# A change to a kernel

A Trainium2 kernel in raw Bass. Each change is traced through the code before it is run; then its result is given, and at the end why.

## The inputs

From the reference program:

~~~python
D_MODEL = 1024
BATCH = 1
SEQ = 2048
DEPTH = 1
DEC_BATCH = 8
DEC_SEQ = 8
PAST_LEN = 16384
PAGE_SIZE = 128
MIX_WIDTH = D_MODEL
CONV_WIDTH = MIX_WIDTH // 2
CONV_GROUPS = 8
CONV_K = 3
M_WIDTH = MIX_WIDTH - CONV_WIDTH
M_HEADS = 4
HEAD_DIM = M_WIDTH // M_HEADS
N_META = 16
CHUNK = 128
EPS = 1e-6
PROJ_SPLITS = [CONV_WIDTH, CONV_WIDTH, CONV_WIDTH, CONV_WIDTH,
               M_WIDTH, M_WIDTH, M_WIDTH, M_WIDTH, M_WIDTH,
               M_HEADS, M_HEADS]
PROJ_WIDTH = sum(PROJ_SPLITS)
kernel_name = 'hymba_conv_mlstm_decode_step'
_drawn_inputs = setup_inputs
def setup_inputs(seed: int = 0) -> dict:
    key = jax.random.key(seed)
    ks = jax.random.split(key, 16)
    f32 = jnp.float32
    return {
        'x_prompt': jax.random.normal(ks[0], (BATCH, SEQ, D_MODEL), f32),
        'x_sample': jax.random.normal(ks[1], (DEC_BATCH, DEC_SEQ, D_MODEL), f32),
        'state_conv': jax.random.normal(ks[2], (DEC_BATCH, CONV_K - 1, CONV_WIDTH), f32),
        'state_mlstm_c': 0.5 * jax.random.normal(ks[3], (DEC_BATCH, M_HEADS, HEAD_DIM, HEAD_DIM), f32),
        'state_mlstm_n': 0.5 * jax.random.normal(ks[4], (DEC_BATCH, M_HEADS, HEAD_DIM), f32),
        'state_mlstm_m': jax.random.normal(ks[5], (DEC_BATCH, M_HEADS), f32),
        'meta_tokens': jax.random.normal(ks[6], (N_META, D_MODEL), f32),
        'norm_gain': 1.0 + 0.05 * jax.random.normal(ks[7], (D_MODEL,), f32),
        'w_in': jax.random.normal(ks[8], (D_MODEL, PROJ_WIDTH), f32) * D_MODEL ** -0.5,
        'conv_w': jax.random.normal(ks[9], (CONV_K, CONV_WIDTH), f32) * CONV_K ** -0.5,
        'b_igate': 0.1 * jax.random.normal(ks[10], (M_HEADS,), f32),
        'b_fgate': jnp.linspace(3.0, 6.0, M_HEADS, dtype=f32) + 0.1 * jax.random.normal(ks[11], (M_HEADS,), f32),
        'mh_norm_gain': 1.0 + 0.05 * jax.random.normal(ks[12], (M_WIDTH,), f32),
        'w_out': jax.random.normal(ks[13], (MIX_WIDTH, D_MODEL), f32) * MIX_WIDTH ** -0.5,
        'final_norm_gain': 1.0 + 0.05 * jax.random.normal(ks[14], (D_MODEL,), f32),
    }
def setup_inputs(seed=0):
    import zlib
    import numpy as np
    out = dict(_drawn_inputs(seed))
    spreads = {}
    factors = {'meta_tokens': 2.695, 'mh_norm_gain': 5.424}
    for name, (base, spread) in spreads.items():
        noise = np.random.default_rng([zlib.crc32(name.encode()), seed]).standard_normal(out[name].shape)
        drawn = base * np.exp(spread * noise) if base else spread * noise
        out[name] = __import__('jax').numpy.asarray(drawn.astype(out[name].dtype))
    for name, factor in factors.items():
        out[name] = (out[name] * factor).astype(out[name].dtype)
    return out
~~~

## The kernel

This version passes the check below. Parts that the changes do not touch are left out, as marked.

~~~python
import concourse.bass as bass
from concourse import mybir
from contextlib import ExitStack
F32 = mybir.dt.float32
F16 = mybir.dt.float16
BF16 = mybir.dt.bfloat16
ALU = mybir.AluOpType
ACT = mybir.ActivationFunctionType
P = 128
D = 1024
KT = D // P
SEQ = 2048
# ... lines 13 to 15 left out
H = 4
CW = 512
NB, CH = 4, 4
BT = CH * P
# ... lines 20 to 24 left out
K, V, Q, GC, HC, GB, ZC, O, ZM = range(9)
NT = 9
TILE_COL = {GB: 0, GC: CW, HC: 2 * CW, ZC: 3 * CW, Q: 4 * CW, K: 5 * CW, V: 6 * CW, O: 7 * CW, ZM: 8 * CW}
IG_COL, FG_COL = 9 * CW, 9 * CW + H
GR = 32 + H
A_COL = 40
DV1 = P + 1
STATES_IN = DB * H + DB * 2 * H
STATES_OUT = STATES_IN + 3 * H
PARAMS = KT + 4 * H
STAGES = 3
XBUF = 3
SEGS = [(0, META)] + [(META + DS * i, DS) for i in range(DB)]
SAMPLE_ROUNDS = [(0, 3), (3, 6), (6, 8)]
UNITS = SEQ // (2 * P)
A11, A12, A22, S1, S2, S3, S4 = range(7)
YOPS = 7
B_T1, B_T2, B_T3, B_T4, B_21, B_22, B_11 = range(7)
SLAB_HIGH = {K: 0, V: 1, Q: 2, GC: 3, HC: 4, GB: 5, ZC: 6, O: 7}
SLAB_LOW = {t + 1: slab for t, slab in SLAB_HIGH.items() if t < O}
T0_PRO = 2 + 2 * CH
T1_PRO = 4
X_HALF = {HC: (3,), GB: (5,), ZC: (7,)}
# ... lines 48 to 54 stand in the diff
    for t in range(NT):
        names += [("mix", t)] if b == 0 else []
        names += {V: [] if first and b == 0 else ["hT"], Q: ["kT"]}.get(t, [])
        names += [("x", r) for r in X_HALF.get(t, ()) + X_END.get(t, ())] if first else []
    return names
def t1_uses(b, first):
    names = []
    for t in range(NT):
        names += {K: ["mix cols"] if b == 0 else [], Q: ["cols"]}.get(t, []) if first else []
        names += {Q: ["args"], GC: ["kv"], HC: ["score"], GB: ["num"], O: ["hT"]}.get(t, []) if b == 0 else []
        names += [("state", t - V)] if b == 1 and t in (V, Q, GC) else []
        names += {ZC: ["gates"], ZM: ["next cols"] if b == NB - 2 else []}.get(t, []) if first else []
    return names
def ordinal(uses, before, g, b, name, first):
    turn = sum(len(uses(x, False)) for x in range(NB))
    start = before + sum(len(uses(x, True)) for x in range(NB - 1))
    if first:
        return before + sum(len(uses(x, True)) for x in range(b)) + uses(b, True).index(name)
# ... lines 73 to 82 left out
def nth(g, b):
    return g * NB + b
class Order:
    def __init__(self, eng, sem, per_turn):
        self.eng, self.sem, self.per_turn, self.n, self.base, self.last = eng, sem, per_turn, 0, 0, None
    def did(self, instruction):
        instruction.then_inc(self.sem, 1)
        self.n += 1
        self.last = (self.sem, self.base + self.n)
    def mark(self, instruction, sem, value):
        self.last = (sem, value)
    def settle(self):
        if self.last:
            self.eng.wait_ge(*self.last)
# ... lines 97 to 101 left out
    def enter(self, g):
        self.settle()
        self.start, self.base, self.last = self.n, (g - 1) * self.per_turn, None
    def leave(self, turns):
        assert self.n - self.start == self.per_turn, (self.sem, self.n - self.start, self.per_turn)
        self.base, self.last = (turns - 1) * self.per_turn, None
def build(nc, x_prompt, x_sample, state_conv, state_c, state_n, state_m, meta, norm_gain, w_in, conv_w,
# ... lines 109 to 111 left out
    with ctx:
# ... lines 113 to 155 left out
        dp = sb("dp", [P, BT])
        eh = sb("eh", [P, BT])
        kw = sb("kw", [P, BT])
        u, gcs, yc = sb("u", [P, BT + 2]), sb("gcs", [P, BT]), sb("yc", [P, BT])
        tz, to = sb("tz", [P, BT]), sb("to", [P, BT])
        ysum = sb("ysum", [P, 2, 4, P])
        G, zs = (ysum[:, i, :, :].rearrange("p o t -> p (o t)") for i in range(2))
# ... lines 163 to 166 left out
        ysumst = sb("ysumst", [P, 2, 4, 2, P], F16)
# ... lines 168 to 190 left out
        yops = [[w_pair(Wh, Q), w_pair(Wl, Q), w_pair(Wh, HC), w_pair(Wl, HC)],
# ... lines 192 to 195 left out
        SMP = [T1, PB[0]]
# ... lines 197 to 228 left out
        y_sums, y_sums_high, y_sums_low, y_out_s = (
            sem(n) for n in ("y_sums", "y_sums_high", "y_sums_low", "y_out_s"))
# ... lines 231 to 257 left out
        def y_quarter(ap, m):
            return ap.rearrange("p (r m t) -> p r m t", r=2, m=2)[:, :, m, :]
# ... lines 260 to 274 left out
        def load_rows(queue, done, at, *parts):
            for src in parts:
# ... lines 277 to 363 left out
        def _(pool):
# ... lines 365 to 377 left out
            def x_power(unit):
                n = MIX if unit == 0 else P
                pool.wait_ge(x_sq, unit + 1)
                pool.tensor_scalar(msx[0:n, unit:unit + 1], ssx[0:n, unit:unit + 1], 1.0 / D, EPS, ALU.mult, ALU.add).then_inc(x_ms, 1)
# ... lines 382 to 405 left out
            step(pool.memset(rbm[:, :], 0.0))
            x_power(4)
            step(pool.memset(qm[:, :], 0.0))
            for at, n in SEGS[1:]:
                step(pool.affine_select(out=mixmask[:, at:at + n], in_=mixmask[:, at:at + n], compare_op=ALU.is_ge,
                                        fill=NEG, base=-at, pattern=[[0, n]], channel_multiplier=1))
            step(pool.memset(segind[:, :], 1.0))
            step(pool.affine_select(out=segind[:, :], in_=segind[:, :], compare_op=ALU.is_ge, fill=0.0, base=-META,
                                    pattern=[[-DS, DB]], channel_multiplier=1))
            pool.affine_select(out=segind[:, :], in_=segind[:, :], compare_op=ALU.is_ge, fill=0.0, base=META + DS - 1,
                               pattern=[[DS, DB]], channel_multiplier=-1).then_inc(const2, 1)
            pool.wait_ge(const2, 1)
            def store_y(g, b, part):
                done, out = ((yc_low, y_out_c), (ym_low, y_out_m))[part]
                pool.wait_ge(done, nth(g, b) + 1)
                ops = y_ops[2 * b:2 * b + 2, bass.ds(g, 1), :, :].rearrange("r g p e -> p (r g) e")
                src = yst[:, part, :, :, :].rearrange("p (r m) s t -> p r (m s t)", r=2)
                if part:
# ... lines 424 to 430 stand in the diff
            def output_sums(slab):
                pool.wait_ge(w_in_s[slab % STAGES], slab_loads(slab))
                if slab > 1:
                    pool.wait_ge(wo_low, slab - 1)
                raw, sums = w_raw(slab), wtmp[slab % 2]
                b11, b12, b21, b22 = raw[:, 0, 0, :], raw[:, 0, 1, :], raw[:, 1, 0, :], raw[:, 1, 1, :]
                for op, x, y in ((B_T1, b12, b11), (B_T2, b22, sums[:, B_T1, :]), (B_T3, b22, b12), (B_T4, b21, sums[:, B_T2, :])):
                    pool.tensor_tensor(sums[:, op, :], x, y, ALU.subtract).then_inc(wo_sums, 1)
                    pool.wait_ge(wo_sums, 4 * slab + op + 1)
            def store_mixed(g, part):
                done, out = ((mx_yc_low, mx_out_c), (mx_ym_low, mx_out_m))[part]
                pool.wait_ge(done, g + 1)
                dst = y_mid[bass.ds(g + H * part, 1), :, :, 0:MIX].rearrange("k p s t -> p (k s) t")
                pool.dma_start(dst, ystm[:, part, :, :]).then_inc(out, 16)
            def pool_block(g, b, first, following=None):
                if first:
                    x_power(1 + CH * (b + 1))
                if following == "output weights":
                    output_sums(0)
                if not (first and b == 0):
                    store_y(g if b else g - 1, b - 1 if b else NB - 1, 1)
# ... lines 452 to 457 stand in the diff
                if not (first and b == 0):
                    store_sums(g if b else g - 1, b - 1 if b else NB - 1)
                if b == 0:
                    pool.wait_ge(mx_ms, g + 1)
                    pool.tensor_tensor(hm[:, 4:5], hm[:, 3:4], halves[0:MIX, 0:1], ALU.pow).then_inc(mx_rs, 1)
                    store_mixed(g, 0)
                if b == 1:
                    pool.wait_ge(mx_states, g + 1)
                    dst = c_s[:, bass.ds(g, 1), :, :].rearrange("b h d v -> d (b h) v")
                    pool.dma_start(dst, cs[:, :, 0:P]).then_inc(cs_out, 16)
                if following == "output weights":
                    for slab in range(5, 7):
                        output_sums(slab)
                store_y(g, b, 0)
                if following == "output weights":
                    output_sums(7)
                pool.wait_ge(h_ms, nth(g, b) + 1)
                pool.tensor_tensor(hrs[:, :], hms[:, :], halves[:, :], ALU.pow).then_inc(h_rs, 1)
                if b == 0:
                    store_mixed(g, 1)
                if b == NB - 1:
                    pool.wait_ge(s_free, nth(g, b) * 3 + 3)
                    pool.dma_start(c_p[0, bass.ds(g, 1), :, :].rearrange("h d v -> d (h v)"), cn[:, 0:P]).then_inc(cn_out, 16)
            for b in range(NB - 1):
                pool_block(0, b, True)
            with pool.Fori(1, H) as g:
                pool_block(g - 1, NB - 1, False)
                for b in range(NB - 1):
# ... lines 486 to 491 stand in the diff
                pool.wait_ge(p1_copied, n + 1)
                z1, z2 = Z[n % 2]
                for part in (z1[:, BT:D], z2[:, BT:D], z2[:, 0:BT]):
                    pool.tensor_tensor(part, part, p1s[n % 2], ALU.add).then_inc(x_plus, 1)
            def b_power(tile, n):
                pool.wait_ge(b_ms, tile + 1)
                pool.tensor_tensor(rsx[0:n, tile:tile + 1], msx[0:n, tile:tile + 1], halves[0:n, 0:1], ALU.pow).then_inc(b_rs, 1)
            def store_unit(n):
                for m in (1, 0):
                    b_power(1 + 2 * n + 1 - m, P)
                for m in (1, 0) if n < UNITS - 1 else ():
                    pool.wait_ge(b_out, 1 + 2 * n + 1 - m + 1)
                    r0 = (2 * n + m) * P
                    pool.dma_start(y_prompt[0, r0:r0 + P, :], Z[n % 2][m]).then_inc(b_store[n % 2], 16)
            pool.wait_ge(finals, 1)
            pool.dma_start(m_p.rearrange("o h -> h o"), mst[:, NB * CH + 1:NB * CH + 2]).then_inc(out_sem, 16)
            pool.dma_start(m_s.rearrange("b h -> h b"), smn[:, :]).then_inc(out_sem, 16)
            b_power(0, DB * DS)
# ... lines 510 to 531 left out
        def _(pe):
            mm = nc.tensor.matmul
            def split_product(out, wh, wl, k0, k1, tok, n):
                for k in range(k0, k1):
# ... lines 536 to 538 left out
                    last = mm(out, wl[:, k, :], xh, start=False, stop=(k == KT - 1))
                return last
            def value_product(out, tok, n):
                for k in range(KT):
# ... lines 543 to 545 left out
                    last = mm(out, xl, Wh[:, V, k, :], start=False, stop=(k == KT - 1))
                return last
# ... lines 548 to 551 left out
            def x_round(unit, r, count):
# ... lines 553 to 560 left out
                for k in range(4):
                    last = nc.tensor.transpose(bank_[:, k * n:k * n + n], xs[unit % XBUF][0:n, (4 * r + k) * P:(4 * r + k + 1) * P],
                                               ident[0:n, 0:n])
                last.then_inc(t0_full, 1)
            def gates(rounds, tok, n, count):
                pe.wait_ge(x_low, rounds)
                use_t1(count)
                for k in range(KT):
                    mm(T1[:, 0:n], Wg[:, k, :], xTh[:, k, tok:tok + n], start=(k == 0), stop=False)
                    last = mm(T1[:, 0:n], Wg[:, k, :], xTl[:, k, tok:tok + n], start=False, stop=(k == KT - 1))
                last.then_inc(t1_full, 1)
# ... lines 572 to 580 left out
            def transposed(src, count):
                use_t0(count)
                for c in range(CH):
                    last = nc.tensor.transpose(T0[:, c * P:(c + 1) * P], src[:, c * P:(c + 1) * P], ident[:, :])
                last.then_inc(t0_full, 1)
            def chunk(g, b, c, first):
                n = nth(g, b)
# ... lines 588 to 599 left out
                mm(out, dp[:, c * P:(c + 1) * P], v1[:, c, :], start=True, stop=False)
                last = mm(out, eh[:, c * P:(c + 1) * P], cn[:, :], start=False, stop=True)
                if c == CH - 1:
                    last.then_inc(n_full, 1)
# ... lines 604 to 606 left out
            def at_half(g, b, t, first):
                n = nth(g, b)
# ... lines 609 to 627 left out
            def at_end(g, b, t, first):
                n = nth(g, b)
# ... lines 630 to 641 left out
                if t == GC:
# ... lines 643 to 645 left out
                    for c in range(CH):
                        cc = slice(c * P, (c + 1) * P)
                        last = mm(S[:, cc], kf[:, cc], qf[:, cc], start=True, stop=True)
                    last.then_inc(s_full, 1)
# ... lines 650 to 665 left out
            def mixed_end(g, b, t, first):
# ... lines 667 to 675 left out
                if t == HC:
# ... lines 677 to 692 left out
            def pe_block(g, b, first):
                for t in range(NT):
# ... lines 695 to 705 left out
                    if t == V:
                        for c in range(CH):
                            if c == CH // 2:
                                at_half(g, b, t, first)
                            last = value_product(out[:, c * P:(c + 1) * P], tok0(b) + c * P, P)
                        last.then_inc(tile_done, 1)
# ... lines 712 to 741 left out
            for h in range(2):
# ... lines 743 to 745 left out
                for k, i, op in terms:
                    mm(SMP[h][:, :], ysmp[:, k, :], w_operand(xTh, i, op), start=(k == 0 and op == B_11), stop=False)
                    last = mm(SMP[h][:, :], ysmp[:, k, :], w_operand(xTl, i, op), start=False, stop=(k == KT - 1))
                last.then_inc(smp_full, 1)
            pe.wait_ge(n_free, NB * H)
            transposed(eh, t0(H, 0, "hT", False) - t0_uses(0, False).index("hT"))
            def product(n, bank_, y_op, w_op, start):
                for i in range(H):
# ... lines 754 to 758 left out
                    last = mm(bank_[:, :], yl, wh, start=False, stop=(i == H - 1), skip_group_check=not start)
                last.then_inc(prod_done, 1)
# ... lines 761 to 770 left out
            for n in range(UNITS):
# ... lines 772 to 778 left out
                product(n, two, S2, B_T2, True)
                if n > 1:
                    pe.wait_ge(c12_out, n - 1)
                product(n, three, S1, B_T1, True)
# ... lines 783 to 785 left out
                product(n, two, S3, B_T3, False)
# ... lines 787 to 791 left out
                product(n, three, S4, B_22, False)
# ... lines 793 to 797 left out
        def _(act):
# ... lines 799 to 845 left out
            def mixed_start(g, b, t, first):
                count = t0(g, b, ("mix", t), first)
                src = T0[:, 0:MIX]
                if t in (HC, GB):
# ... lines 850 to 855 left out
                    mark(copy(v1m[:, 0:P], T0[0:MIX, 0:P], 1 / WS).then_inc(t0_free, 1), t0_free, count + 1)
                if t == Q:
                    act.wait_ge(mx_q, g)
                    mark(copy(qfm[:, :], src, 1 / WS).then_inc(t0_free, 1), t0_free, count + 1)
                if t == GC:
                    act.wait_ge(mx_gc_used, g)
                    mark(copy(gcm[:, :], src, 1 / WS).then_inc(t0_free, 1), t0_free, count + 1)
                if t == ZC:
                    act.wait_ge(mx_g, g)
                    mark(fn(tzm[:, :], src, ACT.Tanh, scale=0.5 / WS).then_inc(mx_tanh_zc, 1), mx_tanh_zc, g + 1)
                if t == O:
                    mark(fn(tom[:, :], src, ACT.Tanh, scale=0.5 / WS).then_inc(t0_free, 1), t0_free, count + 1)
                if t == ZM:
                    mark(fn(tzm[:, :], src, ACT.Tanh, scale=0.5 / WS).then_inc(mx_tanh_zm, 1), mx_tanh_zm, g + 1)
            def heads_high(g, b, count):
                n = nth(g, b)
                act.wait_ge(t0_free, count + 1)
                act.wait_ge(y_out_m, (n - 1) * 16)
# ... lines 874 to 880 stand in the diff
            def at_half(g, b, t, first):
                if first and b == 0:
                    for tile in SPLIT_AT_HALF.get(t, ()):
                        split_w(0, tile)
                if t == V and not (first and b == 0):
                    heads_high(g, b, t0(g, b, "hT", first))
                if t == GC and not (first and b == 0):
                    sums_high(g, b)
                if t == GC and b == 0:
                    act.wait_ge(t1_full, t1(g, b, "args", first) + 1)
                    did(fn(dpm[:, :], T1[0:MIX, 0:MIX], ACT.Exp))
                    mark(fn(ehm[:, :], T1[:, P:P + MIX], ACT.Exp).then_inc(t1_free, 1), t1_free, t1(g, b, "args", first) + 1)
                if first:
                    for r in X_HALF.get(t, ()):
                        x_high_part(1 + CH * (b + 1) + r // 2, r % 2, t0(g, b, ("x", r), first))
                    if b == 0 and t == K:
                        columns_part(0, 1, MIX, t1(g, b, "mix cols", first))
                    if t == Q:
# ... lines 899 to 901 left out
            def evacuate(g, b, t):
                n = nth(g, b)
                i, left = evacuations(g, b, t)
                src, free = PB[i][:, :], p_free[i]
                if t in (HC, GB):
# ... lines 907 to 909 left out
                    mark(copy(kf[:, :], src, SK / WS).then_inc(free, 1), free, left + 1)
                if t == V:
                    mark(copy(v1[:, :, 0:P], chunks(src), 1 / WS).then_inc(free, 1), free, left + 1)
                if t == Q:
                    act.wait_ge(q_scaled, n)
                    mark(copy(qf[:, :], src, 1 / WS).then_inc(free, 1), free, left + 1)
                if t == GC:
                    act.wait_ge(gc_used, n)
                    mark(copy(gcs[:, :], src, 1 / WS).then_inc(free, 1), free, left + 1)
                if t == ZC:
                    act.wait_ge(g_done, n)
                    mark(fn(tz[:, :], src, ACT.Tanh, scale=0.5 / WS).then_inc(tanh_zc, 1), tanh_zc, n + 1)
                if t == O:
                    mark(fn(to[:, :], src, ACT.Tanh, scale=0.5 / WS).then_inc(free, 1), free, left + 1)
                if t == ZM:
                    act.wait_ge(yc_ready, n + 1)
                    mark(fn(tz[:, :], src, ACT.Tanh, scale=0.5 / WS).then_inc(tanh_zm, 1), tanh_zm, n + 1)
            def at_end(g, b, t, first):
# ... lines 928 to 933 stand in the diff
                        act.wait_ge(full, value)
                        for c in range(CH):
                            cc = slice(c * P, (c + 1) * P)
                            last = fn(out[:, cc], src[:, cc], ACT.Exp, bias=sel[:, c, kind:kind + 1])
                            if c < CH - 1:
                                did(last)
                        mark(last.then_inc(free, 1), free, value)
                if t == GB and b == 0:
                    act.wait_ge(mx_rec, g + 1)
                    mark(fn(junk[0:MIX, 0:P], T1[0:MIX, 0:P], ACT.Square, scale=hm[:, 1:2], accum_out=hm[:, 2:3]).then_inc(mx_sq, 1), mx_sq, g + 1)
                if t == ZC:
                    act.wait_ge(yc_ready, n + 1)
                    act.wait_ge(y_out_c, n * 16)
                    mark(fn(yst[:, 0, :, 0, :], chunks(yc[:, :]), ACT.Copy).then_inc(yc_high, 1), yc_high, n + 1)
                    if b == 0:
                        act.wait_ge(mx_yc, g + 1)
                        act.wait_ge(mx_out_c, g * 16)
                        mark(fn(ystm[:, 0, 0, :], ycm[:, :], ACT.Copy).then_inc(mx_yc_high, 1), mx_yc_high, g + 1)
                if t == O:
                    act.wait_ge(rec_ready, n + 1)
                    for c in range(CH):
                        last = fn(junk[:, 0:P], N[c // 2][:, (c % 2) * DV1:(c % 2) * DV1 + P], ACT.Square,
                                  scale=rec[:, c:c + 1], accum_out=hss[:, c:c + 1])
                        if c < CH - 1:
                            did(last)
                    mark(last.then_inc(h_sq, 1), h_sq, n + 1)
# ... lines 960 to 985 left out
            def act_block(g, b, first, following):
# ... lines 987 to 992 left out
                for t in range(NT):
# ... lines 994 to 996 left out
                    if t in (HC, GB):
                        x_end(b, t, first)
                    evacuate(g, b, t)
                    if t not in (HC, GB):
                        x_end(b, t, first)
                    at_end(g, b, t, first)
                    if following == "weights":
                        act.wait_ge(tile_done, nth(g, b) * NT + (t + 1))
# ... lines 1005 to 1008 left out
                    if following == "output weights":
                        if t in (K, HC):
                            act.wait_ge(tile_done, nth(g, b) * NT + (K if t == K else V) + 1)
# ... lines 1012 to 1080 left out
        def _(dve):
            order = Order(dve, dve_step, DVE_TURN)
            did, mark = order.did, order.mark
            tt, ts, stt, scan, copy, reciprocal, memset = (order.after(op) for op in (
# ... lines 1085 to 1092 left out
            def x_low_part(i):
# ... lines 1094 to 1096 left out
                mark(tt(xTl[:, 4 * r:4 * r + 4, tok:tok + n], xtmp[i % 2][:, 0:4 * n].rearrange("p (k t) -> p k t", k=4),
                   xTh[:, 4 * r:4 * r + 4, tok:tok + n], ALU.subtract).then_inc(x_low, 1), x_low, i + 1)
            def x_gain(unit, r, count0):
                n, i = (MIX if unit == 0 else P), 2 * unit + r
                dve.wait_ge(t0_full, count0 + 1)
                mark(tt(xtmp[i % 2][:, 0:4 * n].rearrange("p (k t) -> p k t", k=4), x_bank(count0)[:, 0:4 * n].rearrange("p (k t) -> p k t", k=4),
                   wide(gain[:, 4 * r:4 * r + 4], n), ALU.mult).then_inc(t0_free, 1), t0_free, count0 + 1)
            def gate_abs(unit, n):
                dve.wait_ge(g_logits, unit + 1)
                count = GATE_COUNTS[unit]
                mark(stt(grow[:, 0:n], T1[64:64 + GR, 0:n], 1.0 / WS, grow[:, 0:n], ALU.mult, ALU.add).then_inc(t1_free, 1), t1_free, count + 1)
                f, t = grow[0:H, 0:n], gt[:, 0:n]
                mark(stt(t, f, -1.0, f, ALU.mult, ALU.min).then_inc(g_abs, 1), g_abs, unit + 1)
            def gate_scan(unit, tok, n):
# ... lines 1111 to 1113 left out
                did(stt(lf[:, 0:n], f, 0.0, t, ALU.min, ALU.subtract))
                if unit:
                    did(scan(bcum[:, :], restart[:, :], lf[:, :], 0.0, ALU.mult, ALU.add))
                else:
                    did(scan(bcum[:, 0:MIX], remix[:, :], lf[:, 0:MIX], 0.0, ALU.mult, ALU.add))
                did(copy(t, grow[32:GR, 0:n]))
                did(tt(a, t, bcum[:, 0:n], ALU.subtract))
                for c in range(CH if unit else 1):
# ... lines 1122 to 1125 left out
                    did(tt(mst[:, before + 1:before + 2], bcum[:, end:end + 1], mrow[:, end:end + 1], ALU.add))
            def gate_turn(unit, tok, n):
# ... lines 1128 to 1130 left out
                if unit == 0:
                    did(copy(t, a))
                    did(tt(samples(t)[:, :, 0], samples(t)[:, :, 0], sm0[:, :], ALU.max))
                    did(scan(mrow[:, META:MIX], forget[:, :], t[:, META:MIX], 0.0, ALU.add, ALU.max))
                else:
                    dve.wait_ge(t1_free, COLS_COUNTS[unit - 1] + 1)
                if unit:
# ... lines 1138 to 1140 left out
                    did(tt(chunks(trr[32:GR, :]), chunks(a), wide(ends, P), ALU.subtract))
                    did(tt(drl[:, k * H:2 * k * H].rearrange("p (c h) -> p c h", h=H), wide(before, H), each_head(k), ALU.mult))
                else:
                    k, before = DB, sm0[:, :]
                    did(ts(rows[96:96 + H, 0:META], mrow[:, 0:META], -1.0, None, ALU.mult))
                    did(tt(samples(rows[96:96 + H, :]), wide(before, DS), samples(mrow), ALU.subtract))
                    did(ts(trr[32:GR, 0:META], a[:, 0:META], mrow[:, META - 1:META], None, ALU.subtract))
                    did(tt(samples(trr[32:GR, :]), samples(a), wide(ends, DS), ALU.subtract))
                    did(copy(rows[64:64 + H, :], mrow[:, 0:n]))
                did(stt(trr[0:H, 0:n], bcum[:, 0:n], -1.0, mrow[:, 0:n], ALU.mult, ALU.subtract))
                did(tt(rl[:, 0:k], before, ends, ALU.subtract))
                if unit == 0:
                    did(tt(smn[:, :], samples(bcum)[:, :, DS - 1], ends, ALU.add))
                mark(tt(drl[:, 0:k * H].rearrange("p (c h) -> p c h", h=H), wide(rl[:, 0:k], H), each_head(k), ALU.mult)
                     .then_inc(rows_ready, 1), rows_ready, unit + 1)
            def gate_parts(tok):
                block_of, rest = slice(tok, tok + BT), lf[:, :]
                did(copy(mparts[0:H, block_of], mrow[:, :]))
                did(tt(rest, mrow[:, :], mparts[0:H, block_of], ALU.subtract))
                did(copy(mpart[:, :], rest))
                did(copy(mparts[32:GR, block_of], mpart[:, :]))
                did(tt(mparts[64:64 + H, block_of], rest, mpart[:, :], ALU.subtract))
            def each_head(segments):
                return selh[0:H, :].unsqueeze(1).broadcast_to([H, segments, H])
            def split_w(g, t):
                dve.wait_ge(w_high, g * NT + (t + 1))
                mark(stt(Wl[:, t, :, :], wst[t % STAGES][:, :, :], WS, Wh[:, t, :, :], ALU.mult, ALU.subtract).then_inc(w_low, 1), w_low, g * NT + (t + 1))
# ... lines 1168 to 1171 left out
            def conv(out, g, tap):
                did(ts(out, tap(0), cwt[:, bass.ds(g, 1), 0], None, ALU.mult))
                for j in (1, 2):
                    did(stt(out, tap(j), cwt[:, bass.ds(g, 1), j], out, ALU.mult, ALU.add))
            def mixed_start(g, b, t, first):
# ... lines 1177 to 1181 left out
                if t == HC:
# ... lines 1183 to 1193 left out
                if t == ZC:
                    dve.wait_ge(mx_tanh_zc, g + 1)
                    mark(stt(zsm[:, :], tzm[:, :], 1.0, src, ALU.add, ALU.mult).then_inc(t0_free, 1), t0_free, at + 1)
                    dve.wait_ge(t0_free, at + 1)
                    mark(stt(ycm[:, :], ycm[:, :], 0.5 / WS, zsm[:, :], ALU.mult, ALU.mult).then_inc(mx_yc, 1), mx_yc, g + 1)
                if t == ZM:
                    dve.wait_ge(t0_free, t0(g, b, ("mix", O), first) + 1)
                    did(ts(tom[:, :], tom[:, :], 1.0, mhg[:, bass.ds(g, 1)], ALU.add, ALU.mult))
                    dve.wait_ge(mx_tanh_zm, g + 1)
                    mark(stt(zsm[:, :], tzm[:, :], 1.0, src, ALU.add, ALU.mult).then_inc(t0_free, 1), t0_free, at + 1)
                    dve.wait_ge(t0_free, at + 1)
                    mark(stt(Gm[:, :], tom[:, :], 0.25 / WS, zsm[:, :], ALU.mult, ALU.mult).then_inc(mx_g, 1), mx_g, g + 1)
                    dve.wait_ge(mx_g, g + 1)
                    dve.wait_ge(t1_full, t1(g, b, "hT", first) + 1)
                    mark(tt(ymm[:, :], T1[:, 0:MIX], Gm[:, :], ALU.mult).then_inc(t1_free, 1), t1_free, t1(g, b, "hT", first) + 1)
            def heads_out(g, b, at):
                n = nth(g, b)
                dve.wait_ge(t0_full, at + 1)
# ... lines 1212 to 1232 stand in the diff
                dve.wait_ge(full, n * 3 + (2 + c // 2))
                mark(stt(cn[:, :], cn[:, :], sel[:, c, 2:3], kv[:, 0:DV1], ALU.mult, ALU.add).then_inc(free, 1), free, n * 3 + (2 + c // 2))
            def at_half(g, b, t, first):
                n = nth(g, b)
                if first and b == 0:
                    for tile in SPLIT_AT_HALF.get(t, ()):
                        split_w(0, tile)
                if t == V and not (first and b == 0):
                    heads_out(g, b, t0(g, b, "hT", first))
                if t == Q:
                    if first:
                        select(g, b, first)
                    dve.wait_ge(t0_full, t0(g, b, "kT", first) + 1)
                    mark(tt(chunks(kw[:, :]), chunks(T0[:, :]), wide(sel[:, :, 1], P), ALU.mult).then_inc(t0_free, 1), t0_free, t0(g, b, "kT", first) + 1)
                if t == GC and b == 0:
                    dve.wait_ge(t1_free, t1(g, b, "args", first) + 1)
                    mark(tt(qdiag, samples(ehm), samples(qfm), ALU.mult).then_inc(mx_q, 1), mx_q, g + 1)
                if t == ZC:
                    if b == 0:
                        dve.wait_ge(cn_meta, g + 1)
                    else:
                        dve.wait_ge(s_free, n * 3)
                    update(g, b, 0)
                if t == O:
                    dve.wait_ge(s_free, n * 3 + 2)
                    update(g, b, 2)
                    if first:
                        gate_scan(b + 2, tok0(b + 1), BT)
                        if b == NB - 2:
                            gate_turn(b + 2, tok0(b + 1), BT)
                if first:
                    for r in X_HALF.get(t, ()):
                        x_gain(1 + CH * (b + 1) + r // 2, r % 2, t0(g, b, ("x", r), first))
                        x_low_part(2 * (1 + CH * (b + 1)) + r)
            def evacuate(g, b, t):
                n = nth(g, b)
# ... lines 1269 to 1274 stand in the diff
                    j, before = evacuations(g, b, GC)
                    dve.wait_ge(p_free[j], before + 1)
                    mark(stt(u[:, 2:], src, 1 / WS, gcs[:, :], ALU.mult, ALU.mult).then_inc(free, 1), free, left + 1)
                    dve.wait_ge(free, left + 1)
                    mark(ts(yc[:, :], u[:, 0:BT], cwt[:, bass.ds(g, 1), 0], None, ALU.mult).then_inc(gc_used, 1), gc_used, n + 1)
                    dve.wait_ge(gc_used, n + 1)
                    did(stt(yc[:, :], u[:, 1:1 + BT], cwt[:, bass.ds(g, 1), 1], yc[:, :], ALU.mult, ALU.add))
                    did(stt(yc[:, :], u[:, 2:2 + BT], cwt[:, bass.ds(g, 1), 2], yc[:, :], ALU.mult, ALU.add))
                    if b == NB - 1:
                        did(pick(cpo[:, bass.ds(g, 1), :].rearrange("p o j -> p (o j)"), u[:, BT:BT + 2]))
                if t == GB:
                    dve.wait_ge(tile_done, n * NT + (t + 1))
                    mark(stt(yc[:, :], src, 1 / WS, yc[:, :], ALU.mult, ALU.mult).then_inc(free, 1), free, left + 1)
                if t == ZC:
# ... lines 1289 to 1294 stand in the diff
                if t == ZM:
                    j, before = evacuations(g, b, O)
                    dve.wait_ge(p_free[j], before + 1)
                    did(ts(to[:, :], to[:, :], 1.0, mhg[:, bass.ds(g, 1)], ALU.add, ALU.mult))
                    dve.wait_ge(tanh_zm, n + 1)
                    mark(stt(zs[:, :], tz[:, :], 1.0, src, ALU.add, ALU.mult).then_inc(free, 1), free, left + 1)
                    dve.wait_ge(free, left + 1)
                    mark(stt(G[:, :], to[:, :], 0.25 / WS, zs[:, :], ALU.mult, ALU.mult).then_inc(g_done, 1), g_done, n + 1)
            def select(g, b, first):
                n = nth(g, b)
                if first and b == 0:
                    dve.wait_ge(const2, 1)
                if first or b == NB - 1:
                    dve.wait_ge(t1_free, COLS_COUNTS[b + 1] + 1)
                dve.wait_ge(tile_done, n * NT + 1)
                dve.wait_ge(e_ready, n)
                if b == 0:
                    factors(g)
                mark(pick(sel[:, :, :], cols[:, 1 + CH * b:1 + CH * (b + 1), :, bass.ds(g, 1)].rearrange("p c k o -> p c (k o)"))
                     .then_inc(sel_ready, 1), sel_ready, n + 1)
            def factors(g):
                one = bass.ds(g, 1)
                did(ts(selneg[:, :], ones[0:64 + H, :], seln[0:64 + H, one], None, ALU.mult))
                did(pick(selm[:, :], cols[0:MIX, 0, 0:2, one].rearrange("p k o -> p (k o)")))
                did(pick(dselm[:, :], decs[:, :, one].rearrange("p k o -> p (k o)")))
                ts(rbm[0:H, :], ones[0:H, 0:MIX], selh[0:H, one], None, ALU.mult)
                ts(rbm[32:GR, :], rows[64:64 + H, :], seln[64:64 + H, one], None, ALU.mult)
                did(ts(rbm[64:64 + H, :], rows[96:96 + H, :], selh[96:96 + H, one], None, ALU.mult))
            def at_end(g, b, t, first):
                n = nth(g, b)
                if t == K and not first:
                    select(g, b, first)
                if t == Q:
                    dve.wait_ge(e_ready, n + 1)
                    mark(tt(eh[:, :], eh[:, :], qf[:, :], ALU.mult).then_inc(q_scaled, 1), q_scaled, n + 1)
                if t == GC:
# ... lines 1331 to 1338 stand in the diff
                    dve.wait_ge(yc_high, n + 1)
                    mark(tt(yst[:, 0, :, 1, :], chunks(yc[:, :]), yst[:, 0, :, 0, :], ALU.subtract).then_inc(yc_low, 1), yc_low, n + 1)
                if t == O:
                    dve.wait_ge(a_free, n * 3 + 3)
                    update(g, b, 3)
                    if b == NB - 1:
                        dve.wait_ge(s_free, n * 3 + 3)
                        did(pick(npo[:, bass.ds(g, 1)], cn[:, P:DV1]))
                    dve.wait_ge(n_full, n + 1)
                    for i in range(2):
                        nv = N[i][:, 0:2 * DV1].rearrange("p (c v) -> p c v", c=2)
                        did(copy(den[:, 2 * i:2 * i + 2], nv[:, :, P]))
                    did(stt(den[:, :], den[:, :], -1.0, den[:, :], ALU.mult, ALU.max))
                    did(tt(den[:, :], den[:, :], sel[:, :, 0], ALU.max))
                    mark(reciprocal(rec[:, :], den[:, :]).then_inc(rec_ready, 1), rec_ready, n + 1)
                    dve.wait_ge(h_sq, n + 1)
                    mark(ts(hms[:, :], hss[:, :], 1.0 / P, EPS, ALU.mult, ALU.add).then_inc(h_ms, 1), h_ms, n + 1)
                    dve.wait_ge(h_rs, n + 1)
                    did(tt(hf[:, :], rec[:, :], hrs[:, :], ALU.mult))
                    for i in range(2):
                        nv = N[i][:, 0:2 * DV1].rearrange("p (c v) -> p c v", c=2)[:, :, 0:P]
                        last = tt(eh[:, 2 * P * i:2 * P * (i + 1)].rearrange("p (c v) -> p c v", c=2), nv,
                                  wide(hf[:, 2 * i:2 * i + 2], P), ALU.mult)
                    mark(last.then_inc(n_free, 1), n_free, n + 1)
                if b == 0:
                    mixed_end(g, b, t, first)
                if b == 1 and t in (V, Q, GC):
# ... lines 1366 to 1368 left out
                    for i in range(i0, i1):
                        ins = stt(cs[:, i, :], cs[:, i, :], dselm[:, i:i + 1], T1[:, (i - i0) * DV1:(i - i0 + 1) * DV1], ALU.mult, ALU.add)
# ... lines 1371 to 1386 left out
            def mixed_end(g, b, t, first):
# ... lines 1388 to 1391 left out
                if t == HC:
                    at = t1(g, b, "score", first)
                    dve.wait_ge(t1_full, at + 1)
                    mark(tt(dpm[:, :], dpm[:, :], T1[0:MIX, 0:MIX], ALU.mult).then_inc(t1_free, 1), t1_free, at + 1)
                if t == O:
                    dve.wait_ge(t0_free, t0(g, b, ("mix", V), first) + 1)
                    mark(tt(v1x[:, :, :], v1m[:, :].unsqueeze(1).broadcast_to([MIX, DB, DV1]), wide(segind[:, :], DV1), ALU.mult)
                         .then_inc(mx_v_wide, 1), mx_v_wide, g + 1)
                if t == GB:
# ... lines 1401 to 1406 left out
                    did(tt(hm[:, 0:1], hm[:, 0:1], selm[:, 0:1], ALU.max))
                    mark(reciprocal(hm[:, 1:2], hm[:, 0:1]).then_inc(mx_rec, 1), mx_rec, g + 1)
                    dve.wait_ge(mx_sq, g + 1)
                    mark(ts(hm[:, 3:4], hm[:, 2:3], 1.0 / P, EPS, ALU.mult, ALU.add).then_inc(mx_ms, 1), mx_ms, g + 1)
                    dve.wait_ge(mx_rs, g + 1)
                    did(tt(hm[:, 5:6], hm[:, 1:2], hm[:, 4:5], ALU.mult))
                    mark(ts(hnm[:, :], T1[0:MIX, 0:P], hm[:, 5:6], None, ALU.mult).then_inc(t1_free, 1), t1_free, at + 1)
                if t == ZC:
                    dve.wait_ge(mx_yc_high, g + 1)
                    mark(tt(ystm[:, 0, 1, :], ycm[:, :], ystm[:, 0, 0, :], ALU.subtract).then_inc(mx_yc_low, 1), mx_yc_low, g + 1)
                if t == ZM:
                    dve.wait_ge(mx_ym_high, g + 1)
                    mark(tt(ystm[:, 1, 1, :], ymm[:, :], ystm[:, 1, 0, :], ALU.subtract).then_inc(mx_ym_low, 1), mx_ym_low, g + 1)
            def output_low(slab):
# ... lines 1421 to 1424 left out
                did(stt(w11[1][:, part], raw[:, 0, 0, :], WS, w11[0][:, part], ALU.mult, ALU.subtract))
                did(stt(low[1][:, 1:3, :], raw[:, 1, :, :], WS, high[1][:, 1:3, :], ALU.mult, ALU.subtract))
                did(stt(low[0], wtmp[slab % 2][:, 0:3, :], WS, high[0], ALU.mult, ALU.subtract))
                mark(stt(low[1][:, 0, :], wtmp[slab % 2][:, 3, :], WS, high[1][:, 0, :], ALU.mult, ALU.subtract).then_inc(wo_low, 1), wo_low, slab + 1)
            def dve_block(g, b, first, following):
                for t in range(NT):
# ... lines 1431 to 1438 left out
                    if b == 0 and t == HC:
# ... lines 1440 to 1465 left out
            did(stt(Wg[:, :, 64:64 + H], wgst[:, :, H:2 * H], WS, Wg[:, :, 0:H], ALU.mult, ALU.subtract))
            mark(stt(Wg[:, :, 96:96 + H], wgst[:, :, 0:H], WS, Wg[:, :, 32:GR], ALU.mult, ALU.subtract).then_inc(g_low, 1), g_low, 1)
# ... lines 1468 to 1494 left out
            split_w(0, 0)
            gate_scan(0, 0, MIX)
            gate_turn(0, 0, MIX)
            split_w(0, 1)
            split_w(0, 2)
            did(copy(identb[:, :], ident[:, :]))
            did(ts(seln[:, :], selh[:, :], -1.0, None, ALU.mult))
            gate_abs(1, BT)
            gate_scan(1, MIX, BT)
            gate_turn(1, MIX, BT)
            for b in range(NB - 1):
                dve_block(0, b, True, None)
            with dve.Fori(1, H) as g:
                order.enter(g)
                dve_block(g - 1, NB - 1, False, "weights")
                for b in range(NB - 1):
                    dve_block(g, b, False, None)
            order.leave(H - 1)
# ... lines 1513 to 1519 stand in the diff
                mark(ts(msx[0:n, tile:tile + 1], ssx[0:n, tile:tile + 1], 1.0 / D, EPS, ALU.mult, ALU.add).then_inc(b_ms, 1), b_ms, tile + 1)
            def b_final(tile, z, n):
                dve.wait_ge(b_rs, tile + 1)
                mark(stt(z, z, rsx[0:n, tile:tile + 1], fgain[0:n, :], ALU.mult, ALU.mult).then_inc(b_out, 1), b_out, tile + 1)
            def add_bank(z, bank_, done, value):
                mark(stt(z, bank_, 1 / WS, z, ALU.mult, ALU.add).then_inc(done, 1), done, value)
            n = DB * DS
            dve.wait_ge(smp_r_in, 16)
            for h in range(2):
                dve.wait_ge(smp_full, h + 1)
                z = zsmp[0:n, h * BT:(h + 1) * BT]
                add_bank(z, SMP[h][0:n, :], smp_added, 2 * h + 1)
                dve.wait_ge(smp_added, 2 * h + 1)
                add_bank(z, SMP[h][n:2 * n, :], smp_added, 2 * h + 2)
            b_mean(0, n)
            dve.wait_ge(fg_in, 16)
            b_final(0, zsmp[0:n, :], n)
            for n in range(UNITS):
# ... lines 1538 to 1575 left out
def kernel(**inputs):
# ... lines 1577 to 1586 left out
    for i, shape in enumerate(_OUTS):
# ... lines 1588 to 1592 left out
~~~

## The check

Each version is built for the chip and then run in the instruction-level simulator with its race detector on. The run must end, and the outputs must be finite and agree with the reference within bounds. A version can fail by a data race, a semaphore race, a deadlock, NaN or inf, wrong values, a read of memory that it has not written, or a refusal by the build. The simulator fills memory that was never written with NaN and refuses most reads of bytes that still belong to an earlier tile.

## Change 1, to the kernel above

~~~diff
--- before.py
+++ after.py
@@ -48,7 +48,7 @@
 X_END = {V: (0,), Q: (1,), GC: (2,), HC: (4,), GB: (6,)}
 X_SQUARE = {K: 0, Q: 1, GC: 2, HC: 3}
 SPLIT_AT_HALF = {Q: (4,), GC: (5,), HC: (6,), GB: (7,), ZC: (8,)}
-DVE_TURN = 72
+DVE_TURN = 60
 ACT_TURN = 37
 def t0_uses(b, first):
     names = []
@@ -424,7 +424,19 @@
                     pool.dma_start(ops[:, :, A12 * 2 * P:(A22 + 1) * 2 * P], src).then_inc(out, 16)
                 else:
                     pool.dma_start(ops[:, :, 0:2 * P], src[:, :, 0:2 * P]).then_inc(out, 16)
+            def y_operands(g, b):
+                n = nth(g, b)
+                for i, (op, x, y) in enumerate(((S1, y_quarter(yc[:, :], 1), y_quarter(dp[:, :], 1)),
+                                                (S2, ysum[:, :, 0, :], y_quarter(yc[:, :], 0)),
+                                                (S3, y_quarter(yc[:, :], 0), y_quarter(yc[:, :], 1)),
+                                                (S4, y_quarter(dp[:, :], 0), ysum[:, :, 1, :]))):
+                    pool.tensor_tensor(ysum[:, :, op - S1, :], x, y, ALU.add if op == S1 else ALU.subtract).then_inc(y_sums, 1)
+                    pool.wait_ge(y_sums, n * 4 + (i + 1))
             def store_sums(g, b):
+                pool.wait_ge(y_sums_high, nth(g, b) + 1)
+                parts = ysumst[:, :, :, :, :].rearrange("p r o s t -> p (r o) s t")
+                pool.tensor_tensor(parts[:, :, 1, :], ysum[:, :, :, :].rearrange("p r o t -> p (r o) t"), parts[:, :, 0, :],
+                                   ALU.subtract).then_inc(y_sums_low, 1)
                 pool.wait_ge(y_sums_low, nth(g, b) + 1)
                 dst = y_ops[2 * b:2 * b + 2, bass.ds(g, 1), :, S1 * 2 * P:].rearrange("r g p e -> p (r g) e")
                 pool.dma_start(dst, ysumst[:, :, :, :, :].rearrange("p r o s t -> p r (o s t)")).then_inc(y_out_s, 16)
@@ -452,6 +464,8 @@
                 if first:
                     for c in range(1, CH):
                         x_power(1 + CH * (b + 1) + c)
+                if not (first and b == 0):
+                    y_operands(g if b else g - 1, b - 1 if b else NB - 1)
                 if following == "output weights":
                     for slab in range(1, 5):
                         output_sums(slab)
@@ -486,6 +500,7 @@
                     pool_block(g, b, False)
             pool_block(H - 1, NB - 1, False, "output weights")
             store_y(H - 1, NB - 1, 1)
+            y_operands(H - 1, NB - 1)
             store_sums(H - 1, NB - 1)
             def residuals(n):
                 pool.wait_ge(r_in[n % 2], 32 * (n // 2 + 1))
@@ -874,7 +889,7 @@
                 mark(fn(yst[:, 1, :, 0, :], chunks(dp[:, :]), ACT.Copy).then_inc(ym_high, 1), ym_high, n)
             def sums_high(g, b):
                 n = nth(g, b)
-                act.wait_ge(y_sums, n)
+                act.wait_ge(y_sums, 4 * n)
                 act.wait_ge(y_out_s, (n - 1) * 16)
                 mark(fn(ysumst[:, :, :, 0, :].rearrange("p r o t -> p (r o) t"), ysum[:, :, :, :].rearrange("p r o t -> p (r o) t"),
                         ACT.Copy).then_inc(y_sums_high, 1), y_sums_high, n)
@@ -928,6 +943,7 @@
                 n = nth(g, b)
                 if t == Q:
                     act.wait_ge(ym_low, n)
+                    act.wait_ge(y_sums, 4 * n)
                     act.wait_ge(sel_ready, n + 1)
                     for out, src, kind, full, free, value in ((dp, A, 3, a_full, a_free, n * 3 + 1),
                                                               (eh, N[0], 4, e_full, e_ready, n + 1)):
@@ -1212,21 +1228,8 @@
                 dve.wait_ge(g_done, n)
                 mark(tt(dp[:, :], T0[:, :], G[:, :], ALU.mult).then_inc(t0_free, 1), t0_free, at + 1)
                 dve.wait_ge(ym_high, n)
-                for op, x, y in ((S1, y_quarter(yc[:, :], 1), y_quarter(dp[:, :], 1)),
-                                 (S2, ysum[:, :, 0, :], y_quarter(yc[:, :], 0)),
-                                 (S3, y_quarter(yc[:, :], 0), y_quarter(yc[:, :], 1)),
-                                 (S4, y_quarter(dp[:, :], 0), ysum[:, :, 1, :])):
-                    last = tt(ysum[:, :, op - S1, :], x, y, ALU.add if op == S1 else ALU.subtract)
-                    if op < S4:
-                        did(last)
-                mark(last.then_inc(y_sums, 1), y_sums, n)
                 dve.wait_ge(ym_high, n)
                 mark(tt(yst[:, 1, :, 1, :], chunks(dp[:, :]), yst[:, 1, :, 0, :], ALU.subtract).then_inc(ym_low, 1), ym_low, n)
-            def sums_low(g, b):
-                n = nth(g, b)
-                dve.wait_ge(y_sums_high, n)
-                mark(tt(ysumst[:, :, :, 1, :].rearrange("p r o t -> p (r o) t"), ysum[:, :, :, :].rearrange("p r o t -> p (r o) t"),
-                        ysumst[:, :, :, 0, :].rearrange("p r o t -> p (r o) t"), ALU.subtract).then_inc(y_sums_low, 1), y_sums_low, n)
             def update(g, b, c):
                 n = nth(g, b)
                 kv, full, free = ((A, a_full, a_free), (S, s_full, s_free))[c % 2]
@@ -1269,6 +1272,7 @@
                 i, left = evacuations(g, b, t)
                 src, free = PB[i][:, :], p_free[i]
                 if t == HC:
+                    dve.wait_ge(y_sums, 4 * n)
                     if b:
                         did(copy(u[:, 0:2], u[:, BT:BT + 2]))
                     dve.wait_ge(tile_done, n * NT + (t + 1))
@@ -1289,6 +1293,7 @@
                     j, before = evacuations(g, b, GB)
                     dve.wait_ge(p_free[j], before + 1)
                     dve.wait_ge(tanh_zc, n + 1)
+                    dve.wait_ge(y_sums_low, n)
                     mark(stt(zs[:, :], tz[:, :], 1.0, src, ALU.add, ALU.mult).then_inc(free, 1), free, left + 1)
                     dve.wait_ge(free, left + 1)
                     mark(stt(yc[:, :], yc[:, :], 0.5 / WS, zs[:, :], ALU.mult, ALU.mult).then_inc(yc_ready, 1), yc_ready, n + 1)
@@ -1331,8 +1336,6 @@
                     dve.wait_ge(s_full, n * 3 + 1)
                     dve.wait_ge(a_free, n * 3 + 1)
                     mark(tt(dp[:, :], dp[:, :], S[:, :], ALU.mult).then_inc(s_free, 1), s_free, n * 3 + 1)
-                if t == HC and not (first and b == 0):
-                    sums_low(g, b)
                 if t == ZC:
                     dve.wait_ge(a_free, n * 3 + 2)
                     update(g, b, 1)
@@ -1513,7 +1516,6 @@
             dve_block(H - 1, NB - 1, False, "output weights")
             n_last = NB * H
             heads_out(H, 0, t0(H, 0, "hT", False) - t0_uses(0, False).index("hT"))
-            sums_low(H, 0)
             mark(memset(den[:, 0:1], 0.0).then_inc(finals, 1), finals, 1)
             def b_mean(tile, n):
                 dve.wait_ge(b_sq, tile + 1)
~~~

### Trace

1. Hunks in order.
 - `DVE_TURN` goes from 72 to 60.
 - Pool gains `y_operands` (writes `ysum`, reads `yc` and `dp`, four increments of `y_sums`). `store_sums` gains a wait on `y_sums_high` and a subtract into `ysumst`.
 - `pool_block` calls `y_operands` after the loop of `x_power` calls, and the tail calls it once more.
 - `sums_high` on ACT waits for `4 * n`.
 - ACT `at_end` at Q gains `act.wait_ge(y_sums, 4 * n)`.
 - DVE `heads_out` loses the four sums, and `sums_low` disappears with its two calls.
 - DVE `evacuate` waits for `y_sums` at HC and for `y_sums_low` at ZC.

2. Does the constant 60 agree with the code? The removed loop called `did(last)` for S1, S2 and S3, and `mark` does not count. One turn of the hardware loop runs `heads_out` four times, which makes 12, and 72 - 12 = 60. The removed `sums_low` used only `mark`. The assertion in `leave` holds as before.

3. Do the `y_sums` counts agree? `y_operands` for block m waits for `4m + 1` to `4m + 4`. In block n it is called with m = n - 1, so it ends at `4n`. For n = 1 that is 4, for n = 8 it is 32, and the tail call with m = 15 ends at 64. ACT and DVE wait for `4 * n`. The values are consistent, and at n = 0 the waits are for 0.

4. Are the operands legal for Pool? `ysum`, `yc`, `dp` and `ysumst` all come from `sb(...)`, so they are in SBUF and no PSUM is touched. S1 has shape [P, 2, P]: `y_quarter` on [P, 512] gives r = 2, t = 128, and `ysum[:, :, 0, :]` matches it. The four ops are chained by a wait after each increment. S2 reads S1's result and S4 reads `ysum[:, :, 1, :]`, each after its wait.

5. Is `dp` complete when Pool reads it? `store_y(..., 1)` comes earlier in the same Pool block and executes `pool.wait_ge(done, nth(g, b) + 1)` on `ym_low`. That increment belongs to a DVE instruction after the `dp` product, with a settle between them. `yc` is older still. `G` and `zs` alias `ysum`; their last reads are the `dp` product and the `G` product, both before `ym_low`. The first read is therefore ordered.

6. Are the overwrites ordered? The next write of `dp` is ACT's exponential at Q end, behind `y_sums >= 4n`. The next write of `yc` is DVE at HC, behind the same value. The next write of `zs` is at ZC, behind `y_sums_low >= n`, and `G` follows it on DVE. That low subtract itself follows `y_sums_high`. These memory hazards are covered by the new waits.

7. Those waits make ACT and DVE depend on Pool, so what stands in front of `y_operands` on Pool? Take `pool_block(0, 1, True)`, where n = 1:
 - `x_power(9)` waits for `x_sq >= 10`.
 - `store_y(0, 0, 1)` waits for `ym_low >= 1`.
 - `for c in range(1, CH): x_power(1 + CH * (b + 1) + c)` calls units 10, 11 and 12, each with `pool.wait_ge(x_sq, unit + 1)`, so for 11, 12 and 13.
 - Only then does `y_operands(0, 0)` run and raise `y_sums` to 4.

8. When does `x_sq` reach 12 and 13? `X_SQUARE = {K: 0, Q: 1, GC: 2, HC: 3}` puts the square of chunk 2 at tile GC and of chunk 3 at tile HC. The units that block b handles are `1 + CH * (b + 1) + r // 2`, as `x_high_part` shows, so in block 1 they are 9 to 12. Unit 11 is squared at GC and unit 12 at HC. The instruction that increments `x_sq` is in left-out lines; its place is taken from this table and from Pool's matching unit numbers.

9. Follow ACT in block 1. Its loop runs t = K, V, Q, GC, HC in order, and at the end of Q it meets `act.wait_ge(y_sums, 4 * n)`, a wait for 4. Nothing of tile GC is issued before it passes. If ACT does the squares, `x_sq` stops at 11 (K and Q done). Pool passes `x_power(10)` and stands at `x_power(11)`, waiting for 12. Pool needs ACT's GC, ACT needs Pool's `y_operands`, and the cycle is closed.

10. Could the squares be on DVE and escape this? At Q end DVE executes `dve.wait_ge(e_ready, n + 1)`. `e_ready` is incremented by ACT's second exponential, after the blocked wait. DVE would stop before its GC as well, so the squares of GC and HC are unreachable on either engine.

11. Does block 0 escape? There n = 0 and the ACT wait is for 0, so units 5 to 8 pass. Blocks with `first` false have no `x_power` and would run. The failure is at g = 0, b = 1, on every schedule. Before the change `x_power` preceded only `store_sums`, and ACT did not wait for `y_sums` at Q.

12. Remaining places. `store_sums` needs `sums_high` at GC half and DVE's ZC needs `y_sums_low`. With "output weights", `output_sums(1)` to `output_sums(4)` stand between them and wait on `wo_low`, whose placement is left out. That comes later than the first stop.

13. Weighing: counts, operands and overwrite ordering hold. The cycle of Pool `x_power(11)`, ACT Q end and ACT GC is met in the second block whatever the timing. The one unseen item is the line that increments `x_sq`, and both plausible engines lead to the same stop. The forecast is a deadlock.

Verdict before the run: it deadlocks (chance of passing: 4 in 100).

### Result

The version deadlocked.

~~~text
DeadlockException: Deadlock detected!
simulate(): machine quiescent with 13 timeline(s) still parked — deadlock:
  Core 0: ACT waits for PL, PL waits for ACT.
  The program has branches, so an instruction said to be still to come may never run.
  Core 0: ACT is stuck at I-5819 (EventSemaphore, just before kernel.py:100): y_sums (Sem194) is 0 and must be >= 4. PL I-391 (TensorTensor, kernel.py:433) would add 1, but comes 4 instructions after I-384, where PL is stuck; 31 more instructions would add to it.
  Core 0: PL is stuck at I-384 (TensorScalarPtr, kernel.py:381): x_sq (Sem120) is 11 and must be >= 12. ACT I-5846 (Activation, kernel.py:100) would add 1, but comes 16 instructions after I-5819, where ACT is stuck; 5 more instructions woul
~~~

## Trying a fix

Step 9 found this cycle. In the message, ACT needs `y_sums` at 4 and has 0; PL needs `x_sq` at 12 and has 11, in `x_power(11)`. The message is cut. `y_operands` must run before the loop of `x_power` calls, once `store_y` has seen `ym_low`.

~~~diff
--- before.py
+++ after.py
@@ -462,9 +462,9 @@
                 if not (first and b == 0):
                     store_y(g if b else g - 1, b - 1 if b else NB - 1, 1)
+                if not (first and b == 0):
+                    y_operands(g if b else g - 1, b - 1 if b else NB - 1)
                 if first:
                     for c in range(1, CH):
                         x_power(1 + CH * (b + 1) + c)
-                if not (first and b == 0):
-                    y_operands(g if b else g - 1, b - 1 if b else NB - 1)
                 if following == "output weights":
                     for slab in range(1, 5):
~~~

`y_operands` now needs only `ym_low`, raised at V half, so ACT can pass Q and reach the squares at GC and HC. `y_sums_low` still follows them, but DVE needs it only at ZC. With the output weights, `SLAB_LOW` suggests that `output_sums(4)` needs work from GC, also earlier than ZC. Counts stay unchanged. The remaining risk is a left-out use of `ysum`, `yc` or `dp`, or a left-out wait. Chance of passing: 82 in 100.

The patched version passed the check.

The pass confirms that the cycle is gone in the simulator; the patched version was not run on a chip. The patch cures the fault and keeps the whole change; the loop's `x_power` calls now follow the sums. The tail, which has no `x_power` call, already ran `y_operands` directly after `store_y`. "`y_operands` now needs only `ym_low`" is false: `x_power(1 + CH * (b + 1))` or `output_sums(0)` can still wait in front. The `SLAB_LOW` remark made before this run guesses at left-out lines.

## Why change 1 failed

Each queue meets its waits in program order, and here each needed increment lay behind the other queue's wait. That rule comes from the printed code and the message.

Before the change DVE computed the sums itself, so ACT had no wait for Pool's sums at the end of Q, and Pool could wait there for later squares.

A chip would hang too (not run); the Trainium skill's page "Debugging Trainium Hangs" lists unsatisfiable semaphore waits as a cause.

The trace in hindsight. The forecast was right, by the true cause. Steps 7 to 9 decided it. Steps 8 and 9 rested on a left-out line for which engine squares; the message names ACT, so the DVE alternative of step 10 is moot.

Step 11 is false in "`x_power` preceded only `store_sums`": the later `x_power` calls also stood before the `mx_rs` and `h_rs` powers, `store_mixed` and `store_y(g, b, 0)`.

Step 12 is false in "`output_sums(1)` to `output_sums(4)` stand between them and wait on `wo_low`": with `if slab > 1`, only slabs 2 to 4 wait there. The patched version keeps those slabs between the sums and `store_sums`, so that doubt is settled for the simulator.

To carry over. When work moves to another in-order queue and other engines gain waits for it, list every wait in front of its new place and check that each can be met without anything that comes only after one of the new waits, directly or through a third queue, in the first blocks as well as the steady ones.
